# A change to a kernel

A Trainium2 kernel in raw Bass. Each change is traced through the code before it is run; then its result is given, and at the end why.

## The inputs

From the reference program:

~~~python
D_MODEL = 1024
BATCH = 1
SEQ = 1024
DEPTH = 2
DEC_BATCH = 8
DEC_SEQ = 8
PAST_LEN = 4096
PAGE_SIZE = 128
HEAD_DIM = 64
A_HEADS = 8
A_KV_HEADS = 2
A_GROUP = A_HEADS // A_KV_HEADS
A_WINDOW = 128
A_Q = A_HEADS * HEAD_DIM
A_KV = A_KV_HEADS * HEAD_DIM
B_WIDTH = D_MODEL // 2
CONV_WIDTH = 3
C_WIDTH = D_MODEL // 2
POOL_WINDOWS = (2, 4, 8, 16)
C_GROUPS = len(POOL_WINDOWS)
C_GROUP_WIDTH = C_WIDTH // C_GROUPS
POOL_MAX = max(POOL_WINDOWS)
D_HEADS = 8
D_QKV = D_HEADS * HEAD_DIM
D_BRANCHES = ((128, 1), (512, 4), (2048, 16))
D_WINDOW_MAX = max(w for w, _ in D_BRANCHES)
EVEN_IN = A_Q + 2 * A_KV + 3 * B_WIDTH
EVEN_MIX = A_Q + B_WIDTH
ODD_IN = C_WIDTH + 3 * D_QKV
ODD_MIX = C_WIDTH + D_QKV
D_MLP = 4 * D_MODEL
N_EVEN = (DEPTH + 1) // 2
N_ODD = DEPTH // 2
DEEPNORM_ALPHA = (2 * DEPTH) ** 0.25
DEEPNORM_BETA = (8 * DEPTH) ** -0.25
LN_EPS = 1e-5
kernel_name = "hybrid_swa_conv_pool_dilated_step"
~~~

The reference program's inputs, by name, type and shape:

~~~text
x_prompt: float32 [1, 1024, 1024]
x_sample: float32 [8, 8, 1024]
cache_a_k: float32 [1, 8, 128, 2, 64]
cache_a_v: float32 [1, 8, 128, 2, 64]
state_b_conv: float32 [1, 8, 2, 512]
state_c_pool: float32 [1, 8, 15, 512]
cache_d_k: float32 [1, 8, 2048, 8, 64]
cache_d_v: float32 [1, 8, 2048, 8, 64]
even_w_in: float32 [1, 1024, 2304]
even_b_in: float32 [1, 2304]
a_sinks: float32 [1, 8]
b_conv_w: float32 [1, 3, 512]
even_w_out: float32 [1, 1024, 1024]
even_b_out: float32 [1, 1024]
odd_w_in: float32 [1, 1024, 2048]
odd_b_in: float32 [1, 2048]
c_w_group: float32 [1, 4, 128, 128]
c_scale: float32 [1, 512]
odd_w_out: float32 [1, 1024, 1024]
odd_b_out: float32 [1, 1024]
mlp_w1: float32 [2, 1024, 4096]
mlp_w2: float32 [2, 4096, 1024]
ln1_g: float32 [2, 1024]
ln1_b: float32 [2, 1024]
ln2_g: float32 [2, 1024]
ln2_b: float32 [2, 1024]
~~~

## The kernel

This version passes the check below. Parts that the changes do not touch are left out, as marked.

~~~python
import numpy as np
import concourse.bass as bass
from concourse import mybir
from contextlib import ExitStack
P = 128
D_MODEL, SEQ, DEC_BATCH, DEC_SEQ = 1024, 1024, 8, 8
NS = DEC_BATCH * DEC_SEQ
NT = SEQ + NS
KC = D_MODEL // P
HD = 64
A_HEADS, A_WINDOW = 8, 128
B_WIDTH, CONV_W = 512, 3
D_HEADS = 8
D_BRANCHES = ((128, 1), (512, 4), (2048, 16))
D_WINDOW = 2048
POOL_WINDOWS = (2, 4, 8, 16)
POOL_HIST = 15
ALPHA = float(4 ** 0.25)
EPS = 1e-5
QSCALE = HD ** -0.5
NEG = -1.0e30
N_HB = 8
GROUP = ((0, 384), (384, 384), (768, 320))
TILE_COLS = P
N_TILES = 9
EVEN_IN, EVEN_OUT, MLP_TILES, ODD_IN, ODD_OUT = 18, 8, 64, 16, 8
T_EIN = 0
T_EOUT = T_EIN + EVEN_IN
T_MLP = (T_EOUT + EVEN_OUT, T_EOUT + EVEN_OUT + MLP_TILES + ODD_IN + ODD_OUT)
T_OIN = T_MLP[0] + MLP_TILES
T_OOUT = T_OIN + ODD_IN
W_TILES = T_MLP[1] + MLP_TILES
NSLOT = 4
NRAW = 2
C_EBIN = 0
C_CONV = C_EBIN + EVEN_IN
C_EBOUT = C_CONV + CONV_W * 4
C_OBIN = C_EBOUT + KC
C_CSCALE = C_OBIN + ODD_IN
C_OBOUT = C_CSCALE + 4
C_LNG = C_OBOUT + KC
C_LNB = C_LNG + 4 * KC
N_COLS = C_LNB + 4 * KC
U_EIN = 0
U_EOUT = U_EIN + 3 * EVEN_IN
U_MLP = (U_EOUT + 3 * EVEN_OUT, U_EOUT + 3 * EVEN_OUT + N_HB * 24 + 3 * ODD_IN + 12 + 3 * ODD_OUT)
U_OIN = U_MLP[0] + N_HB * 24
U_OOUT = U_OIN + 3 * ODD_IN + 12
H_UNITS = 12 * N_HB
XS_IN, XS_MIX0, XS_LN0, XS_LN1, XS_MIX1, XS_LN2 = 0, 3, 6, 30, 54, 57
XS_LN = (XS_LN0, XS_LN1, XS_LN2)
NB_D = 10
KEYS_D = NB_D * P + NS
COPY_PARTS = 12
JOBS_D = 8 * D_HEADS
PER_SEQ = JOBS_D // DEC_BATCH
N_JOBS_A = 17
def unit_done_ein(t):
    s, j = divmod(t, 4)
    return U_EIN + 12 * s + (8 + j + 1 if s < 4 else 4 + j + 1)
def build(nc, io):
    F32, F32R = mybir.dt.float32, mybir.dt.float32r
    ALU, ACT, AX = mybir.AluOpType, mybir.ActivationFunctionType, mybir.AxisListType
    ctx = ExitStack()
    with ctx:
        place = [nc.sbuf_base + (-nc.sbuf_base) % 64]
        def at(name, shape, dtype, offset):
            return nc.alloc_sbuf_tensor_at(name, shape, dtype, offset=offset)
        def room(nbytes):
            o = place[0]
            place[0] += -(-nbytes // 64) * 64
            return o
        def small(name, shape):
            n = 4
            for s in shape[1:]:
                n *= s
            return at(name, shape, F32, room(n))
        R = KC * NT * 4
        o_xr, o_hr, o_xs = room(R), room(R), room(2 * R)
        o_ws, o_wr, o_scr = room(NSLOT * 8192), room(NRAW * 4096), room(18432)
        X = at("X", [P, KC, NT], F32, o_xr)
        XS = at("XS", [P, 2, KC, NT], F32R, o_xs)
        HID = at("HID", [P, 2, 4, NT], F32R, o_hr)
        Y = at("Y", [P, KC, NT], F32, o_hr)
        WS = at("WS", [P, NSLOT, 2, 1024], F32R, o_ws)
        WR = at("WR", [P, NRAW, 1024], F32, o_wr)
        ZN = at("ZN", [P, 3, 1024], F32, o_scr)
        RT = at("RT", [P, 2, 384], F32, o_scr + 12288)
        ST = at("ST", [P, 2, 384], F32, o_scr + 15360)
        q = o_xr
        KTA = at("KTA", [P, NT], F32, q)
        VA = at("VA", [P, N_TILES, P], F32, q + 4352)
        CB = at("CB", [P, 2 + SEQ], F32, q + 8960)
        CV = at("CV", [P, NT], F32, q + 8960 + 4160)
        HT = at("HT", [P, NT], F32, q + 8960 + 4160 + 4352)
        KCT = at("KCT", [P, DEC_BATCH, P], F32, q + 21824)
        VCA = at("VCA", [P, DEC_BATCH, P], F32, q + 25920)
        KCA = at("KCA", [P, DEC_BATCH, P], F32, o_hr + R // 2)
        BAS = at("BAS", [P, 4, 192], F32, q + 30016)
        QS = at("QS", [P, DEC_BATCH, 4, DEC_SEQ], F32, q + 33088)
        SMA = at("SMA", [P, 4, 256], F32, o_scr)
        PTA = at("PTA", [P, 8, P], F32, o_scr + 4096)
        OTA = at("OTA", [P, 4, P], F32, o_scr + 8192)
        BA = at("BA", [P, 2, 4, 256], F32, o_scr + 10240)
        VT0 = at("VT0", [P, 2, 384], F32, o_scr)
        KTD = at("KTD", [P, 4, NT], F32, o_xr)
        VD = at("VD", [P, 8, 512], F32, o_xr + R // 2)
        PA = at("PA", [P, 16 + SEQ], F32, o_scr)
        PB = at("PB", [P, 16 + SEQ], F32, o_scr + 4160)
        PO = at("PO", [P, NT], F32, o_scr + 8320)
        SA = at("SA", [P, DEC_BATCH, 23], F32, o_scr + 12672)
        SB = at("SB", [P, DEC_BATCH, 23], F32, o_scr + 13408)
        VT1 = at("VT1", [P, 2, 384], F32, o_scr + 14144)
        TH = at("TH", [P, 2, SEQ], F32, o_xs)
        SMD = at("SMD", [P, 2, SEQ], F32, o_xs + 8192)
        PTD = at("PTD", [P, 2, 8, P], F32, o_xs + 16384)
        OTD = at("OTD", [P, 8, P], F32, o_xs + 24576)
        KCD = at("KCD", [P, NB_D, 512], F32, o_xs + 28672)
        VCD = at("VCD", [P, NB_D, 512], F32, o_xs + 49152)
        KTC = at("KTC", [P, 4, 512], F32, o_wr)
        SMS = at("SMS", [P, KEYS_D], F32, o_scr)
        PTS = at("PTS", [P, NB_D + 1, P], F32, o_scr + 5376)
        BS = at("BS", [P, KEYS_D], F32, o_scr + 11008)
        BNEW = at("BNEW", [P, DEC_BATCH, NS], F32, o_scr + 16384)
        QBD = at("QBD", [P, 2, 4, 32], F32, o_xr + 33792)
        IDN = small("IDN", [P, P])
        COLS = small("COLS", [P, N_COLS])
        SINK = small("SINK", [P, 12])
        RC = small("RC", [P, 4, 16])
        CS = small("CS", [P, 4, DEC_BATCH, 2 + DEC_SEQ])
        BCO = small("BCO", [P, 4, 2])
        KN = small("KN", [NS, 512])
        VN = small("VN", [NS, 512])
        US = small("US", [P, 4, DEC_BATCH, POOL_HIST + DEC_SEQ])
        UO = small("UO", [P, 4, POOL_HIST])
        BNS = small("BNS", [P, 12])
        MV = small("MV", [P, 2])
        VE = small("VE", [P, 1])
        SD = small("SD", [P, 1])
        RS = small("RS", [P, 1])
        NW = small("NW", [P, 1])
        MX = small("MX", [P, 2, 4])
        MXS = small("MXS", [P, 3])
        NM = small("NM", [P, 2, 4])
        DS = small("DS", [P, 4])
        ES = small("ES", [P, 4])
        SUM = small("SUM", [P, 2, 4])
        RD = small("RD", [P, 2, 4])
        GW = small("GW", [P, 4, P])
        assert place[0] <= nc.sbuf_top, (place[0], nc.sbuf_top)
        PS = ctx.enter_context(nc.psum_tensor("PS", [P, 8, 512], F32))
        FT = PS[:, 0:2, :].rearrange("p a b -> p (a b)")
        def bank(b, n=512):
            return PS[:, b, 0:n]
        def sem(name):
            return ctx.enter_context(nc.semaphore(name))
# ... lines 157 to 175 left out
        sd_mm, sd_max, sd_exp, ptd_mm, ptd_evac = sem("sd_mm"), sem("sd_max"), sem("sd_exp"), sem("ptd_mm"), sem("ptd_evac")
        od_mm, od_evac = sem("od_mm"), sem("od_evac")
        ks_in, vs_in, bs_in = sem("ks_in"), sem("vs_in"), sem("bs_in")
        ktc_mm, ktc_evac, qbd_ready, ss_mm, ss_max, ss_exp, ss_prob = (
            sem("ktc_mm"), sem("ktc_evac"), sem("qbd_ready"), sem("ss_mm"), sem("ss_max"), sem("ss_exp"), sem("ss_prob"))
        pts_mm, pts_evac, os_mm, os_evac = sem("pts_mm"), sem("pts_evac"), sem("os_mm"), sem("os_evac")
# ... lines 182 to 184 left out
        def col(i, n=P):
            return COLS[0:n, i:i + 1]
        def tile_rows(t):
            return NS if t == N_TILES - 1 else P
        def job_a(n):
            qb, half = divmod(n, 2)
            if n == N_JOBS_A - 1:
                return 192, 2, 0
            return (P, 1, 0) if qb == 0 else (2 * P, 2, (qb - 1) * P)
        def pieces_d(m):
            nk = m % 8 + 1
            return [(k, min(4, nk - k)) for k in range(0, nk, 4)]
        piece_base = [0]
# ... lines 198 to 200 left out
        PIECES_S = (4, 4, 2)
# ... lines 202 to 204 left out
            def weight(t, first=0):
                if t >= NRAW:
                    sp.wait_ge(w_split, t - NRAW + 1)
                sp.dma_start(WR[:, t % NRAW, :], io["w"][t, :, :]).then_inc(w_in[t % NRAW], 16)
            def weight_loop(i, t0, j):
                t = 8 * i + (t0 + j)
                sp.wait_ge(w_split, t - NRAW + 1)
                sp.dma_start(WR[:, (t0 + j) % NRAW, :],
                             io["w"][bass.ds(t, 1), :, :].rearrange("a p n -> (a p) n")).then_inc(w_in[(t0 + j) % NRAW], 16)
# ... lines 214 to 252 left out
            def load_cache(dst, name, b, done):
                far = io[name][b, :, :].rearrange("(a s) f -> a s f", s=16)
                sp.dma_start(dst[:, 0:8, :], far[:, 0:8, :]).then_inc(done, 16)
                for r in range(4):
                    sp.dma_start(dst[32 * r:32 * r + 32, 8:10, :], far[96:128, 8 + 2 * r:10 + 2 * r, :]).then_inc(done, 16)
# ... lines 258 to 308 left out
            def split(t, slot, raw):
                pool.wait_ge(w_in[raw], 16 * (t // NRAW + 1))
                pool.tensor_copy(WS[:, slot, 0, :], WR[:, raw, :]).then_inc(w_hi, 1)
            def rest(slot, raw, hi):
                pool.wait_ge(w_hi, hi)
                pool.tensor_tensor(WS[:, slot, 1, :], WR[:, raw, :], WS[:, slot, 0, :].bitcast(F32),
                                   ALU.subtract).then_inc(w_split, 1)
            def one(t):
                split(t, t % NSLOT, t % NRAW)
                rest(t % NSLOT, t % NRAW, t + 1)
# ... lines 319 to 359 left out
        def _(act):
# ... lines 361 to 372 left out
            def split_high(stage, src):
                for g, (c0, gw) in enumerate(GROUP):
                    if stage == 0:
                        act.wait_ge(x_in[g], 16)
                    act.activation(XS[:, 0, :, c0:c0 + gw], src[:, :, c0:c0 + gw], ACT.Copy).then_inc(x_hi, 1)
# ... lines 378 to 398 left out
            def v_evac(n, g, dst, last):
                act.wait_ge(vt_mm, n + 1)
                b = PS[:, 4 + n % 2, 0:384].rearrange("p (t f) -> p t f", t=3)
                if g < 2:
                    act.activation(dst, b, ACT.Copy).then_inc(vt_evac, 1)
                else:
                    act.activation(dst, b[:, 0:2, :], ACT.Copy)
                    act.activation(last, b[0:NS, 2, :], ACT.Copy).then_inc(vt_evac, 1)
# ... lines 407 to 416 left out
            def a_exp(n):
                w, nk, k0 = job_a(n)
                act.wait_ge(sa_max, n + 1)
                act.activation(ES[:, :], DS[:, :], ACT.Exp)
                for c in range(4):
                    ins = act.activation(SMA[:, c, 0:w], SMA[:, c, 0:w], ACT.Exp, bias=NM[:, 0, c:c + 1],
                                         accum_out=SUM[:, 0, c:c + 1])
                ins.then_inc(sa_exp, 1)
            def a_pt(n):
                w, nk, k0 = job_a(n)
                act.wait_ge(pta_mm, n + 1)
                src = PS[:, 2:4, :].rearrange("p a (b f) -> p (a b) f", f=P)
                if n < N_JOBS_A - 1:
                    act.activation(PTA[:, 0:4 * nk, :], src[:, 0:4 * nk, :], ACT.Copy).then_inc(pta_evac, 1)
                else:
                    act.activation(PTA[:, 0:4, :], src[:, 0:4, :], ACT.Copy)
                    act.activation(PTA[0:NS, 4:8, :], src[0:NS, 4:8, :], ACT.Copy).then_inc(pta_evac, 1)
            def a_out(qb):
                act.wait_ge(ota_mm, qb + 1)
                act.activation(Y[:, 0:4, qb * P:qb * P + P], PS[:, 5, :].rearrange("p (c f) -> p c f", c=4),
                               ACT.Copy).then_inc(ota_evac, 1)
            for n in range(N_JOBS_A):
                a_exp(n)
# ... lines 440 to 442 left out
            for quad in range(2):
                act.wait_ge(ota_mm, 9)
                for bb in range(4):
                    b = 4 * quad + bb
                    ins = act.activation(Y[:, 0:4, SEQ + 8 * b:SEQ + 8 * b + 8],
                                         PS[:, 5, P * quad + 32 * bb:P * quad + 32 * bb + 32].rearrange("p (c i) -> p c i", c=4),
                                         ACT.Copy)
                ins.then_inc(ota_evac, 1)
            act.wait_ge(ota_evac, 10)
            act.wait_ge(p_evac, U_EOUT)
            split_high(1, Y)
            def hidden_super(l, i, weave, copy):
                for g, (c0, gw) in enumerate(GROUP):
                    for j in range(4):
                        u = 4 * g + j
                        n = 12 * i + (H_UNITS * l + u)
                        act.wait_ge(h_mm, n + 1)
                        act.activation(RT[:, u % 2, 0:gw], bank(4 + u % 2, gw), ACT.Relu).then_inc(h_evac, 1)
                        act.wait_ge(h_evac, n + 1)
                        if not (isinstance(n, int) and n < 2):
                            act.wait_ge(hid_ready, n - 1)
                        act.activation(ST[:, u % 2, 0:gw], RT[:, u % 2, 0:gw], ACT.Square).then_inc(h_sq, 1)
                        act.wait_ge(h_sq, n + 1)
                        act.activation(HID[:, 0, j, c0:c0 + gw], ST[:, u % 2, 0:gw], ACT.Copy).then_inc(hid_hi, 1)
                        cache_copy(*copy, u)
                        if weave is not None and g < 2:
                            ln_weave(weave, 3 + g, j)
            def cache_copy(name, out, b, part):
                n = (D_WINDOW - DEC_SEQ) // COPY_PARTS
                if isinstance(b, int):
                    src, dst = io[name][b:b + 1], io[out][b:b + 1]
                else:
                    src, dst = io[name][bass.ds(b, 1)], io[out][bass.ds(b, 1)]
                src = src[:, DEC_SEQ + n * part:DEC_SEQ + n * (part + 1), :].rearrange("a s f -> a (s f)")
                dst = dst[:, n * part:n * (part + 1), :].rearrange("a s f -> a (s f)")
                act.dma_start(dst.rearrange("a (k f) -> (a k) f", k=16),
                              src.rearrange("a (k f) -> (a k) f", k=16)).then_inc(copied, 16)
            def mlp(l, name, out):
                for g in range(3):
                    for j in range(4):
                        ln_weave(2 * l, g, j)
                hidden_super(l, 0, 2 * l, (name, out, N_HB - 1))
                with act.Fori(0, N_HB - 1) as i:
                    hidden_super(l, i + 1, None, (name, out, i))
                for g in range(3):
                    for j in range(4):
                        ln_weave(2 * l + 1, g, j)
# ... lines 490 to 497 left out
            act.wait_ge(kn_mm, 2)
            act.activation(KN[:, :], PS[0:NS, 3, :], ACT.Copy).then_inc(kn_evac, 1)
            def d_exp(m):
                w = P * (m % 8 + 1)
                act.wait_ge(sd_max, m + 1)
                act.activation(SMD[:, m % 2, 0:w], SMD[:, m % 2, 0:w], ACT.Exp, bias=NM[:, m % 2, 0:1],
                               accum_out=SUM[:, m % 2, 0:1]).then_inc(sd_exp, 1)
            def q_block_diag(b):
                s = b % 2
                act.activation(QBD[0:HD, s, :, 0:DEC_SEQ], Y[0:HD, 4:8, SEQ + 8 * b:SEQ + 8 * b + 8], ACT.Copy)
                act.activation(QBD[HD:P, s, :, DEC_SEQ:2 * DEC_SEQ], Y[HD:P, 4:8, SEQ + 8 * b:SEQ + 8 * b + 8],
                               ACT.Copy).then_inc(qbd_ready, 1)
            act.wait_ge(qbd_zero, 1)
            q_block_diag(0)
            d_exp(0)
            for m in range(JOBS_D):
                for e, (k, nk) in enumerate(pieces_d(m)):
                    n = piece_base[m] + e
                    act.wait_ge(ptd_mm, n + 1)
                    act.activation(PTD[:, m % 2, k:k + nk, :], PS[:, 2 + n % 2, 0:nk * P].rearrange("p (b f) -> p b f", f=P),
                                   ACT.Copy).then_inc(ptd_evac, 1)
                if m + 1 < JOBS_D:
                    d_exp(m + 1)
                b, step = divmod(m, PER_SEQ)
                if step == 6:
                    act.wait_ge(ss_max, b + 1)
                    act.activation(SMS[:, :], SMS[:, :], ACT.Exp, bias=NM[:, 0, 1:2], accum_out=SUM[:, 0, 1:2])\
                       .then_inc(ss_exp, 1)
                if step == 7:
                    if b + 1 < DEC_BATCH:
                        q_block_diag(b + 1)
                    for e, nb in enumerate(PIECES_S):
                        act.wait_ge(pts_mm, 3 * b + e + 1)
                        pb = PS[:, 6 + e % 2, :].rearrange("p (b f) -> p b f", f=P)
                        ins = act.activation(PTS[:, 4 * e:4 * e + nb, :], pb[:, 0:nb, :], ACT.Copy)
                        if e == 2:
                            ins = act.activation(PTS[0:NS, NB_D, :], pb[0:NS, 2, :], ACT.Copy)
                        ins.then_inc(pts_evac, 1)
                if m % 16 == 15:
                    for e in range(2):
                        n = piece_base[m + 1] - 2 + e
                        act.wait_ge(ptd_mm, n + 1)
                        act.activation(Y[:, 4 + m // 16, 512 * e:512 * e + 512], bank(2 + n % 2), ACT.Copy)\
                           .then_inc(ptd_evac, 1)
            act.wait_ge(ptd_evac, piece_base[JOBS_D])
            act.wait_ge(os_evac, DEC_BATCH)
            split_high(2, Y)
            mlp(1, "cache_d_v", "d_vs")
# ... lines 546 to 549 left out
        def _(dve):
            links = [0]
            def link(ins):
                links[0] += 1
                ins.then_inc(dve_link, 1)
                dve.wait_ge(dve_link, links[0])
            def split_low(stage, src):
                for g, (c0, gw) in enumerate(GROUP):
                    dve.wait_ge(x_hi, 3 * stage + g + 1)
                    dve.tensor_tensor(XS[:, 1, :, c0:c0 + gw], src[:, :, c0:c0 + gw],
                                      XS[:, 0, :, c0:c0 + gw].bitcast(F32), ALU.subtract).then_inc(x_split, 1)
# ... lines 561 to 591 left out
            def taken(u):
                return bank(6 + u % 2)
# ... lines 594 to 720 left out
            def hidden_low(l, i, weave):
                for g, (c0, gw) in enumerate(GROUP):
                    for j in range(4):
                        u = 4 * g + j
                        dve.wait_ge(hid_hi, 12 * i + (H_UNITS * l + u + 1))
                        dve.tensor_tensor(HID[:, 1, j, c0:c0 + gw], ST[:, u % 2, 0:gw],
                                          HID[:, 0, j, c0:c0 + gw].bitcast(F32), ALU.subtract).then_inc(hid_ready, 1)
                        if weave is not None and g < 2:
                            ln_weave(weave, 3 + g, j)
            def down_super(l, i, weave):
                for g, (c0, gw) in enumerate(GROUP):
                    for m in range(8):
                        v = 8 * g + m
                        dve.wait_ge(p_mm, 24 * i + (U_MLP[l] + v + 1))
                        dve.tensor_tensor(X[:, m, c0:c0 + gw], X[:, m, c0:c0 + gw], taken(v)[:, 0:gw],
                                          ALU.add).then_inc(p_evac, 1)
                        if weave is not None and m % 2 == 1:
                            ln_weave(weave, g, m // 2)
            def mlp(l):
                hidden_low(l, 0, 2 * l)
                dve.wait_ge(x_scaled, 48 * l + 24)
                with dve.Fori(0, N_HB - 1) as i:
                    down_super(l, i, None)
                    hidden_low(l, i + 1, None)
                down_super(l, N_HB - 1, 2 * l + 1)
# ... lines 746 to 748 left out
            def oin_evac(s, g, j, u):
# ... lines 750 to 761 left out
                elif s == 2:
                    if g == 0 and j == 0:
                        dve.wait_ge(spilled, 48)
                    dve.tensor_scalar(KTD[:, j, c0:c0 + gw], ps, bias, None, ALU.add).then_inc(p_evac, 1)
                else:
                    dve.tensor_scalar(VT1[:, (4 * g + j) % 2, 0:gw], ps, bias, None, ALU.add).then_inc(p_evac, 1)
# ... lines 768 to 791 left out
            def group_evac(c, u0):
                for g, (c0, gw) in enumerate(GROUP):
                    dve.wait_ge(p_mm, u0 + g + 1)
                    dve.tensor_scalar(Y[:, c, c0:c0 + gw], taken(u0 + g)[:, 0:gw], col(C_CSCALE + c), None, ALU.mult)\
                       .then_inc(p_evac, 1)
# ... lines 797 to 812 left out
            def d_scores(m):
                h, qb = divmod(m, 8)
                w = P * (qb + 1)
                if qb == 0:
                    dve.wait_ge(th_in[h % 2], 16 * (h // 2 + 1))
                dve.wait_ge(sd_mm, m + 1)
                s = PS[:, 0:2, :].rearrange("p a b -> p (a b)")
                link(dve.tensor_tensor_reduce(out=SMD[:, m % 2, 0:w], in0=s[:, 0:w], in1=TH[:, h % 2, SEQ - w:SEQ],
                                              scale=1.0, scalar=NEG, op0=ALU.add, op1=ALU.max,
                                              accum_out=MX[:, m % 2, 0:1]))
                dve.tensor_scalar(NM[:, m % 2, 0:1], MX[:, m % 2, 0:1], -1.0, None, ALU.mult).then_inc(sd_max, 1)
            def d_output(m):
                h, qb = divmod(m, 8)
                dve.wait_ge(sd_exp, m + 1)
                link(dve.reciprocal(RD[:, m % 2, 0:1], SUM[:, m % 2, 0:1]))
                dve.wait_ge(od_mm, m + 1)
                if m % 16 == 0 and m:
                    dve.wait_ge(ptd_mm, piece_base[m])
                dve.tensor_scalar(OTD[:, qb, (h % 2) * HD:(h % 2) * HD + HD], PS[:, 4, 0:HD],
                                  RD[:, m % 2, 0:1], None, ALU.mult).then_inc(od_evac, 1)
            def s_take(b, p):
                if p and p % 4 == 0:
                    s_scores(b, p // 4 - 1)
                if p < 12:
                    e, c = divmod(p, 4)
                    n = 12 * b + p
                    nb = PIECES_S[e]
                    dve.wait_ge(ktc_mm, n + 1)
                    dve.tensor_copy(KTC[:, n % 4, 0:nb * P], bank(6, nb * P)).then_inc(ktc_evac, 1)
            def s_scores(b, e):
                k0, k1 = 512 * e, min(512 * e + 512, KEYS_D)
                if e == 2:
                    link(dve.tensor_copy(BS[:, NB_D * P:], BNEW[:, b, :]))
                dve.wait_ge(ss_mm, 3 * b + e + 1)
                dve.tensor_tensor_reduce(out=SMS[:, k0:k1], in0=bank(5, k1 - k0), in1=BS[:, k0:k1], scale=1.0,
                                         scalar=MXS[:, e - 1:e] if e else NEG, op0=ALU.add, op1=ALU.max,
                                         accum_out=MXS[:, e:e + 1]).then_inc(ss_taken, 1)
                dve.wait_ge(ss_taken, 3 * b + e + 1)
                if e == 2:
                    dve.tensor_scalar(NM[:, 0, 1:2], MXS[:, 2:3], -1.0, None, ALU.mult).then_inc(ss_max, 1)
            def s_probs(b):
                dve.wait_ge(ss_exp, b + 1)
                link(dve.reciprocal(RD[:, 0, 1:2], SUM[:, 0, 1:2]))
                dve.tensor_scalar(SMS[:, :], SMS[:, :], RD[:, 0, 1:2], None, ALU.mult).then_inc(ss_prob, 1)
            def s_output(b):
                dve.wait_ge(os_mm, b + 1)
                o = PS[:, 7, 0:P].rearrange("p (c r) -> p c r", c=4)
                dve.tensor_copy(Y[0:HD, 4:8, SEQ + 8 * b:SEQ + 8 * b + 8], o[0:HD, :, 0:DEC_SEQ])
                dve.tensor_copy(Y[HD:P, 4:8, SEQ + 8 * b:SEQ + 8 * b + 8], o[HD:P, :, DEC_SEQ:2 * DEC_SEQ]).then_inc(os_evac, 1)
            dve.memset(QBD[:, :, :, :], 0.0).then_inc(qbd_zero, 1)
            d_scores(0)
            dve.wait_ge(bs_in, 32)
            dve.wait_ge(w_split, T_OOUT + 4)
            for m in range(JOBS_D):
                b, step = divmod(m, PER_SEQ)
                if m + 1 < JOBS_D:
                    d_scores(m + 1)
                if step <= 6:
                    s_take(b, 2 * step)
                d_output(m)
                if step < 6:
                    s_take(b, 2 * step + 1)
                if step == 6:
                    s_probs(b)
                if step == 3 and b:
                    s_output(b - 1)
# ... lines 879 to 887 left out
        def _(pe):
            def product(out, slot, off, nk, src, g, done):
                c0, gw = GROUP[g]
                n = 0
                for k in range(nk):
                    for a, b in ((0, 0), (1, 0), (0, 1)):
                        last = pe.matmul(out[:, 0:gw], WS[:, slot, a, (off + k) * P:(off + k + 1) * P],
                                         src[:, b, k, c0:c0 + gw], start=(n == 0), stop=(n == 3 * nk - 1))
                        n += 1
                last.then_inc(done, 1)
            def unit(u, t, g):
                if g == 0:
                    pe.wait_ge(w_split, t + 1)
                if u >= 2:
                    pe.wait_ge(p_evac, u - 1)
                product(bank(6 + u % 2), t % NSLOT, 0, KC, XS, g, p_mm)
# ... lines 904 to 928 left out
            def v_transpose(n, src, gw):
                if n >= 2:
                    pe.wait_ge(vt_evac, n - 1)
                for tt in range(3):
                    r = min(P, gw - tt * P)
                    last = pe.transpose(PS[0:r, 4 + n % 2, tt * P:tt * P + P], src[:, tt * P:tt * P + r], IDN[:, :])
                last.then_inc(vt_mm, 1)
# ... lines 936 to 950 left out
            pe.wait_ge(vt_evac, 3)
            pe.transpose(PS[0:NS, 4, 0:P], KTA[:, SEQ:NT], IDN[:, :]).then_inc(kn_mm, 1)
            def a_scores(n):
                w, nk, k0 = job_a(n)
# ... lines 955 to 1018 left out
            def a_out(qb):
                pe.wait_ge(oa_evac, 2 * qb + 2)
                if qb:
                    pe.wait_ge(ota_evac, qb)
                for c in range(4):
                    last = pe.transpose(PS[:, 5, c * P:c * P + P], OTA[:, c, :], IDN[:, :])
                last.then_inc(ota_mm, 1)
            def a_slot(v):
                n = v // 2
                if v % 2 == 0:
                    if n:
                        a_values(n - 1)
                    a_scores(n)
                else:
                    a_transpose(n)
                    if n >= 2 and n % 2 == 0:
                        a_out(n // 2 - 1)
# ... lines 1036 to 1053 left out
            def out_projection(l, t0, u0, xs):
                done = [u0 + 12 + 4 * g + 4 for g in range(3)]
                for s in range(2):
                    for g in range(3):
                        if s == 0:
                            pe.wait_ge(x_split, xs + g + 1)
                        for j in range(4):
                            unit(u0 + 12 * s + 4 * g + j, t0 + 4 * s + j, g)
                            if s == 1:
                                ln_weave(2 * l, g, j, done)
                return done
# ... lines 1065 to 1094 left out
            def mlp(l, done):
                hidden_super(l, 0, 2 * l, done)
                with pe.Fori(0, N_HB - 1) as i:
                    down_super(l, i, None)
                    hidden_super(l, i + 1, None, None)
                return down_super(l, N_HB - 1, 2 * l + 1)
            pe.wait_ge(ota_evac, 10)
            done = mlp(0, out_projection(0, T_EOUT, U_EOUT, XS_MIX0))
            def group_product(c, u0):
                pe.wait_ge(po_ready, c + 1)
                for g, (c0, gw) in enumerate(GROUP):
                    pe.wait_ge(p_evac, u0 + g - 1)
                    pe.matmul(bank(6 + (u0 + g) % 2, gw), GW[:, c, :], PO[:, c0:c0 + gw],
                              start=True, stop=True).then_inc(p_mm, 1)
            for s in range(4):
                for g in range(3):
# ... lines 1111 to 1132 left out
            def d_scores(m):
                h, qb = divmod(m, 8)
                w = P * (qb + 1)
                lo = (h % 2) * HD
                if m:
                    pe.wait_ge(sd_max, m)
                for k0 in range(0, w, 512):
                    kw = min(512, w - k0)
                    last = pe.matmul(bank(k0 // 512, kw), Y[lo:lo + HD, 4 + h // 2, qb * P:qb * P + P],
                                     KTD[lo:lo + HD, h // 2, k0:k0 + kw], start=True, stop=True)
                last.then_inc(sd_mm, 1)
            def d_transpose(m):
                pe.wait_ge(sd_exp, m + 1)
                for e, (k, nk) in enumerate(pieces_d(m)):
                    n = piece_base[m] + e
                    if n >= 2:
                        pe.wait_ge(ptd_evac, n - 1)
                    for kb in range(nk):
                        last = pe.transpose(PS[:, 2 + n % 2, kb * P:kb * P + P], SMD[:, m % 2, (k + kb) * P:(k + kb + 1) * P],
                                            IDN[:, :])
                    last.then_inc(ptd_mm, 1)
            def d_values(m):
                h, qb = divmod(m, 8)
                pe.wait_ge(ptd_evac, piece_base[m] + len(pieces_d(m)))
                if m:
                    pe.wait_ge(od_evac, m)
                for kb in range(qb + 1):
                    last = pe.matmul(PS[:, 4, 0:HD], PTD[:, m % 2, kb, :], VD[:, kb, h * HD:h * HD + HD],
                                     start=(kb == 0), stop=(kb == qb))
                last.then_inc(od_mm, 1)
            def s_keys(b, p):
                e, c = divmod(p, 4)
                if p == 0:
                    pe.wait_ge(ks_in, 80 * (b + 1))
                    if b:
                        pe.wait_ge(pts_evac, 3 * b)
                if 12 * b + p:
                    pe.wait_ge(ktc_evac, 12 * b + p)
                for i in range(PIECES_S[e]):
                    last = pe.transpose(PS[:, 6, i * P:i * P + P], KCD[:, 4 * e + i, c * P:c * P + P], IDN[:, :])
                last.then_inc(ktc_mm, 1)
            def s_scores(b, p):
                e, c = divmod(p, 4)
                n = 12 * b + p
                pe.wait_ge(ktc_evac, n + 1)
                if p == 0:
                    pe.wait_ge(qbd_ready, b + 1)
                if c == 0 and 3 * b + e:
                    pe.wait_ge(ss_taken, 3 * b + e)
                rows = slice(32 * c, 32 * c + 32)
                kw = PIECES_S[e] * P
                last = pe.matmul(PS[rows, 5, 0:kw], QBD[:, b % 2, c, :], KTC[:, n % 4, 0:kw], start=True, stop=True)
                if e == 2:
                    last = pe.matmul(PS[rows, 5, kw:kw + NS], QBD[:, b % 2, c, :], KTD[:, c, SEQ:NT], start=True, stop=True)
                if c == 3:
                    last.then_inc(ss_mm, 1)
            def s_step(b, p):
                if p:
                    s_scores(b, p - 1)
                if p < 12:
                    s_keys(b, p)
            def s_transpose(b, e):
                if e == 0:
                    pe.wait_ge(ss_prob, b + 1)
                    if b:
                        pe.wait_ge(os_evac, b)
                if e == 2:
                    pe.wait_ge(pts_evac, 3 * b + 1)
                for i in range(PIECES_S[e]):
                    last = pe.transpose(PS[:, 6 + e % 2, i * P:i * P + P], SMS[:, (4 * e + i) * P:(4 * e + i + 1) * P],
                                        IDN[:, :])
                if e == 2:
                    last = pe.transpose(PS[0:NS, 6, 2 * P:3 * P], SMS[:, NB_D * P:], IDN[:, :])
                last.then_inc(pts_mm, 1)
            def s_values(b, c):
                if c == 0:
                    pe.wait_ge(pts_evac, 3 * b + 3)
                    pe.wait_ge(vs_in, 80 * (b + 1))
                o = PS[:, 7, 32 * c:32 * c + 16]
                for i in range(NB_D):
                    pe.matmul(o, VCD[:, i, c * P:c * P + P], PTS[:, i, 32 * c:32 * c + 16], start=(i == 0), stop=False)
                last = pe.matmul(o, VN[:, c * P:c * P + P], PTS[0:NS, NB_D, 32 * c:32 * c + 16], start=False, stop=True)
                if c == 3:
                    last.then_inc(os_mm, 1)
            pe.wait_ge(p_evac, U_OOUT)
            pe.wait_ge(kn_evac, 2)
            pe.wait_ge(vt_evac, 15)
            d_scores(0)
            for m in range(JOBS_D):
                b, step = divmod(m, PER_SEQ)
                d_transpose(m)
                if m + 1 < JOBS_D:
                    d_scores(m + 1)
                if step <= 6:
                    s_step(b, 2 * step)
                else:
                    s_transpose(b, 0)
                    s_transpose(b, 1)
                d_values(m)
                if step < 6:
                    s_step(b, 2 * step + 1)
                elif step == 7:
                    s_transpose(b, 2)
                if step < 4 and b:
                    s_values(b - 1, step)
                if m % 16 == 15:
                    pe.wait_ge(od_evac, m + 1)
                    for e in range(2):
                        n = piece_base[m + 1] - 2 + e
                        pe.wait_ge(ptd_evac, n - 1)
                        for t in range(4):
                            last = pe.transpose(PS[:, 2 + n % 2, t * P:t * P + P], OTD[:, 4 * e + t, :], IDN[:, :])
                        last.then_inc(ptd_mm, 1)
            for c in range(4):
                s_values(DEC_BATCH - 1, c)
            pe.wait_ge(os_evac, DEC_BATCH)
            done = mlp(1, out_projection(1, T_OOUT, U_OOUT, XS_MIX1))
            for phase in (3, 4):
                for j in range(4):
                    ln_weave(3, phase, j, done)
def slopes(n):
    return 2.0 ** (-8.0 * np.arange(1, n + 1) / n)
def dilated(dist):
    n = sum(((dist >= 0) & (dist <= w) & (dist % d == 0)).astype(np.float64) for w, d in D_BRANCHES)
    return np.where(n > 0, np.log(np.maximum(n, 1)), NEG)
# ... lines 1258 to 1281 left out
    rows = np.zeros((NB_D, P), int)
    for blk in range(8):
        rows[blk] = 16 * p + blk
# ... lines 1285 to 1288 left out
    nb, ni = np.arange(NS)[None, :] // 8, np.arange(NS)[None, :] % 8
# ... lines 1290 to 1294 left out
def kernel(x_prompt, x_sample, cache_a_k, cache_a_v, state_b_conv, state_c_pool, cache_d_k, cache_d_v,
# ... lines 1296 to 1300 left out
    A = np.asarray
    B = DEC_BATCH
    def features(a):
        a = A(a).reshape(-1, a.shape[-1])
        return a.T.reshape(a.shape[1] // P, P, a.shape[0]).transpose(1, 0, 2)
    def in_tiles(w):
        w = A(w)
        n = w.shape[1] // P
        return w.reshape(KC, P, n, P).transpose(2, 1, 0, 3).reshape(n, P, 1024)
    def down_tiles(w):
        return A(w).reshape(4, P, 4, 2, P).transpose(2, 1, 3, 0, 4).reshape(4, P, 1024)
# ... lines 1312 to 1317 left out
    def mlp_tiles(l):
        return [t for h in range(N_HB) for t in (in_tiles(w1[l][:, 512 * h:512 * h + 512]),
                                                 down_tiles(w2[l][512 * h:512 * h + 512]))]
# ... lines 1321 to 1323 left out
    def columns(*vs):
        return [A(v).reshape(-1, P).T for v in vs]
# ... lines 1326 to 1332 left out
    ins = dict(tables())
# ... lines 1334 to 1339 left out
    ins = {k: np.ascontiguousarray(v) for k, v in ins.items()}
# ... lines 1341 to 1345 left out
    io = {k: nc.dram_tensor("in_" + k, v.shape, F32, kind="ExternalInput").ap() for k, v in ins.items()}
    io.update({k: nc.dram_tensor("out_" + k, v, F32, kind="ExternalOutput").ap() for k, v in outs.items()})
    io["spill"] = nc.dram_tensor("spill", (P, KC, NT), F32, kind="Internal").ap()
# ... lines 1349 to 1351 left out
    def tokens(a):
        return a.transpose(2, 1, 0).reshape(a.shape[2], -1)
# ... lines 1354 to 1363 left out
~~~

## The check

Each version is built for the chip and then run in the instruction-level simulator with its race detector on. The run must end, and the outputs must be finite and agree with the reference within bounds. A version can fail by a data race, a semaphore race, a deadlock, NaN or inf, wrong values, a read of memory that it has not written, or a refusal by the build. The simulator fills memory that was never written with NaN and refuses most reads of bytes that still belong to an earlier tile. The race detector takes semaphore waits and drains, with what follows from them, as order. Queue order serves between TensorE's matmuls and transposes, except in the row-tile case below; on another engine it does not order a compute instruction's write after an earlier compute instruction's read, whatever the distance. It also counts as data races, when nothing orders them, two engines on one PSUM bank and 32-partition quadrant, reads included; two matmuls from different row tiles of one tiling mode into one bank and quadrant; and two Pool instructions in which different Q7 cores both read or both write the same 16 partitions, the cores being counted from each operand's start partition. A wait on an engine's compute instruction covers its earlier compute instructions. Most reads of SBUF or PSUM bytes last written under another tensor's name are refused, padding included.

## Change 1, to the kernel above

~~~diff
--- before.py
+++ after.py
@@ -507,18 +507,29 @@
                 act.activation(QBD[0:HD, s, :, 0:DEC_SEQ], Y[0:HD, 4:8, SEQ + 8 * b:SEQ + 8 * b + 8], ACT.Copy)
                 act.activation(QBD[HD:P, s, :, DEC_SEQ:2 * DEC_SEQ], Y[HD:P, 4:8, SEQ + 8 * b:SEQ + 8 * b + 8],
                                ACT.Copy).then_inc(qbd_ready, 1)
+            def s_pt(b, e):
+                nb = PIECES_S[e]
+                act.wait_ge(pts_mm, 3 * b + e + 1)
+                pb = PS[:, 7, :].rearrange("p (b f) -> p b f", f=P)
+                ins = act.activation(PTS[:, 4 * e:4 * e + nb, :], pb[:, 0:nb, :], ACT.Copy)
+                if e == 2:
+                    ins = act.activation(PTS[0:NS, NB_D, :], pb[0:NS, 2, :], ACT.Copy)
+                ins.then_inc(pts_evac, 1)
             act.wait_ge(qbd_zero, 1)
             q_block_diag(0)
             d_exp(0)
+            d_exp(1)
             for m in range(JOBS_D):
                 for e, (k, nk) in enumerate(pieces_d(m)):
                     n = piece_base[m] + e
                     act.wait_ge(ptd_mm, n + 1)
-                    act.activation(PTD[:, m % 2, k:k + nk, :], PS[:, 2 + n % 2, 0:nk * P].rearrange("p (b f) -> p b f", f=P),
+                    act.activation(PTD[:, m % 2, k:k + nk, :], PS[:, 4, 0:nk * P].rearrange("p (b f) -> p b f", f=P),
                                    ACT.Copy).then_inc(ptd_evac, 1)
-                if m + 1 < JOBS_D:
-                    d_exp(m + 1)
+                if m + 2 < JOBS_D:
+                    d_exp(m + 2)
                 b, step = divmod(m, PER_SEQ)
+                if step == 0 and b:
+                    s_pt(b - 1, 2)
                 if step == 6:
                     act.wait_ge(ss_max, b + 1)
                     act.activation(SMS[:, :], SMS[:, :], ACT.Exp, bias=NM[:, 0, 1:2], accum_out=SUM[:, 0, 1:2])\
@@ -526,19 +537,15 @@
                 if step == 7:
                     if b + 1 < DEC_BATCH:
                         q_block_diag(b + 1)
-                    for e, nb in enumerate(PIECES_S):
-                        act.wait_ge(pts_mm, 3 * b + e + 1)
-                        pb = PS[:, 6 + e % 2, :].rearrange("p (b f) -> p b f", f=P)
-                        ins = act.activation(PTS[:, 4 * e:4 * e + nb, :], pb[:, 0:nb, :], ACT.Copy)
-                        if e == 2:
-                            ins = act.activation(PTS[0:NS, NB_D, :], pb[0:NS, 2, :], ACT.Copy)
-                        ins.then_inc(pts_evac, 1)
+                    s_pt(b, 0)
+                    s_pt(b, 1)
                 if m % 16 == 15:
                     for e in range(2):
                         n = piece_base[m + 1] - 2 + e
                         act.wait_ge(ptd_mm, n + 1)
-                        act.activation(Y[:, 4 + m // 16, 512 * e:512 * e + 512], bank(2 + n % 2), ACT.Copy)\
+                        act.activation(Y[:, 4 + m // 16, 512 * e:512 * e + 512], bank(4), ACT.Copy)\
                            .then_inc(ptd_evac, 1)
+            s_pt(DEC_BATCH - 1, 2)
             act.wait_ge(ptd_evac, piece_base[JOBS_D])
             act.wait_ge(os_evac, DEC_BATCH)
             split_high(2, Y)
@@ -815,20 +822,23 @@
                 w = P * (qb + 1)
                 if qb == 0:
                     dve.wait_ge(th_in[h % 2], 16 * (h // 2 + 1))
+                if m >= 2:
+                    dve.wait_ge(ptd_mm, piece_base[m - 2] + len(pieces_d(m - 2)))
                 dve.wait_ge(sd_mm, m + 1)
-                s = PS[:, 0:2, :].rearrange("p a b -> p (a b)")
+                s = PS[:, 2 * (m % 2):2 * (m % 2) + 2, :].rearrange("p a b -> p (a b)")
                 link(dve.tensor_tensor_reduce(out=SMD[:, m % 2, 0:w], in0=s[:, 0:w], in1=TH[:, h % 2, SEQ - w:SEQ],
                                               scale=1.0, scalar=NEG, op0=ALU.add, op1=ALU.max,
                                               accum_out=MX[:, m % 2, 0:1]))
                 dve.tensor_scalar(NM[:, m % 2, 0:1], MX[:, m % 2, 0:1], -1.0, None, ALU.mult).then_inc(sd_max, 1)
+            def d_sum(m):
+                dve.wait_ge(sd_exp, m + 1)
+                link(dve.reciprocal(RD[:, m % 2, 0:1], SUM[:, m % 2, 0:1]))
             def d_output(m):
                 h, qb = divmod(m, 8)
-                dve.wait_ge(sd_exp, m + 1)
-                link(dve.reciprocal(RD[:, m % 2, 0:1], SUM[:, m % 2, 0:1]))
                 dve.wait_ge(od_mm, m + 1)
                 if m % 16 == 0 and m:
                     dve.wait_ge(ptd_mm, piece_base[m])
-                dve.tensor_scalar(OTD[:, qb, (h % 2) * HD:(h % 2) * HD + HD], PS[:, 4, 0:HD],
+                dve.tensor_scalar(OTD[:, qb, (h % 2) * HD:(h % 2) * HD + HD], PS[:, 5, 0:HD],
                                   RD[:, m % 2, 0:1], None, ALU.mult).then_inc(od_evac, 1)
             def s_take(b, p):
                 if p and p % 4 == 0:
@@ -838,13 +848,13 @@
                     n = 12 * b + p
                     nb = PIECES_S[e]
                     dve.wait_ge(ktc_mm, n + 1)
-                    dve.tensor_copy(KTC[:, n % 4, 0:nb * P], bank(6, nb * P)).then_inc(ktc_evac, 1)
+                    dve.tensor_copy(KTC[:, n % 4, 0:nb * P], bank(7, nb * P)).then_inc(ktc_evac, 1)
             def s_scores(b, e):
                 k0, k1 = 512 * e, min(512 * e + 512, KEYS_D)
                 if e == 2:
                     link(dve.tensor_copy(BS[:, NB_D * P:], BNEW[:, b, :]))
                 dve.wait_ge(ss_mm, 3 * b + e + 1)
-                dve.tensor_tensor_reduce(out=SMS[:, k0:k1], in0=bank(5, k1 - k0), in1=BS[:, k0:k1], scale=1.0,
+                dve.tensor_tensor_reduce(out=SMS[:, k0:k1], in0=bank(6, k1 - k0), in1=BS[:, k0:k1], scale=1.0,
                                          scalar=MXS[:, e - 1:e] if e else NEG, op0=ALU.add, op1=ALU.max,
                                          accum_out=MXS[:, e:e + 1]).then_inc(ss_taken, 1)
                 dve.wait_ge(ss_taken, 3 * b + e + 1)
@@ -856,22 +866,24 @@
                 dve.tensor_scalar(SMS[:, :], SMS[:, :], RD[:, 0, 1:2], None, ALU.mult).then_inc(ss_prob, 1)
             def s_output(b):
                 dve.wait_ge(os_mm, b + 1)
-                o = PS[:, 7, 0:P].rearrange("p (c r) -> p c r", c=4)
+                o = PS[:, 5, P:2 * P].rearrange("p (c r) -> p c r", c=4)
                 dve.tensor_copy(Y[0:HD, 4:8, SEQ + 8 * b:SEQ + 8 * b + 8], o[0:HD, :, 0:DEC_SEQ])
                 dve.tensor_copy(Y[HD:P, 4:8, SEQ + 8 * b:SEQ + 8 * b + 8], o[HD:P, :, DEC_SEQ:2 * DEC_SEQ]).then_inc(os_evac, 1)
             dve.memset(QBD[:, :, :, :], 0.0).then_inc(qbd_zero, 1)
             d_scores(0)
+            d_scores(1)
             dve.wait_ge(bs_in, 32)
             dve.wait_ge(w_split, T_OOUT + 4)
             for m in range(JOBS_D):
                 b, step = divmod(m, PER_SEQ)
-                if m + 1 < JOBS_D:
-                    d_scores(m + 1)
                 if step <= 6:
                     s_take(b, 2 * step)
-                d_output(m)
+                d_sum(m)
+                if m + 2 < JOBS_D:
+                    d_scores(m + 2)
                 if step < 6:
                     s_take(b, 2 * step + 1)
+                d_output(m)
                 if step == 6:
                     s_probs(b)
                 if step == 3 and b:
@@ -1134,21 +1146,23 @@
                 h, qb = divmod(m, 8)
                 w = P * (qb + 1)
                 lo = (h % 2) * HD
-                if m:
-                    pe.wait_ge(sd_max, m)
+                if m >= 2:
+                    pe.wait_ge(sd_max, m - 1)
                 for k0 in range(0, w, 512):
                     kw = min(512, w - k0)
-                    last = pe.matmul(bank(k0 // 512, kw), Y[lo:lo + HD, 4 + h // 2, qb * P:qb * P + P],
+                    last = pe.matmul(bank(2 * (m % 2) + k0 // 512, kw), Y[lo:lo + HD, 4 + h // 2, qb * P:qb * P + P],
                                      KTD[lo:lo + HD, h // 2, k0:k0 + kw], start=True, stop=True)
                 last.then_inc(sd_mm, 1)
-            def d_transpose(m):
+            def d_transpose(m, part):
                 pe.wait_ge(sd_exp, m + 1)
                 for e, (k, nk) in enumerate(pieces_d(m)):
+                    if e != part:
+                        continue
                     n = piece_base[m] + e
-                    if n >= 2:
-                        pe.wait_ge(ptd_evac, n - 1)
+                    if n:
+                        pe.wait_ge(ptd_evac, n)
                     for kb in range(nk):
-                        last = pe.transpose(PS[:, 2 + n % 2, kb * P:kb * P + P], SMD[:, m % 2, (k + kb) * P:(k + kb + 1) * P],
+                        last = pe.transpose(PS[:, 4, kb * P:kb * P + P], SMD[:, m % 2, (k + kb) * P:(k + kb + 1) * P],
                                             IDN[:, :])
                     last.then_inc(ptd_mm, 1)
             def d_values(m):
@@ -1156,8 +1170,10 @@
                 pe.wait_ge(ptd_evac, piece_base[m] + len(pieces_d(m)))
                 if m:
                     pe.wait_ge(od_evac, m)
+                if m % PER_SEQ == 4 and m > PER_SEQ:
+                    pe.wait_ge(os_evac, m // PER_SEQ)
                 for kb in range(qb + 1):
-                    last = pe.matmul(PS[:, 4, 0:HD], PTD[:, m % 2, kb, :], VD[:, kb, h * HD:h * HD + HD],
+                    last = pe.matmul(PS[:, 5, 0:HD], PTD[:, m % 2, kb, :], VD[:, kb, h * HD:h * HD + HD],
                                      start=(kb == 0), stop=(kb == qb))
                 last.then_inc(od_mm, 1)
             def s_keys(b, p):
@@ -1169,7 +1185,7 @@
                 if 12 * b + p:
                     pe.wait_ge(ktc_evac, 12 * b + p)
                 for i in range(PIECES_S[e]):
-                    last = pe.transpose(PS[:, 6, i * P:i * P + P], KCD[:, 4 * e + i, c * P:c * P + P], IDN[:, :])
+                    last = pe.transpose(PS[:, 7, i * P:i * P + P], KCD[:, 4 * e + i, c * P:c * P + P], IDN[:, :])
                 last.then_inc(ktc_mm, 1)
             def s_scores(b, p):
                 e, c = divmod(p, 4)
@@ -1181,9 +1197,9 @@
                     pe.wait_ge(ss_taken, 3 * b + e)
                 rows = slice(32 * c, 32 * c + 32)
                 kw = PIECES_S[e] * P
-                last = pe.matmul(PS[rows, 5, 0:kw], QBD[:, b % 2, c, :], KTC[:, n % 4, 0:kw], start=True, stop=True)
+                last = pe.matmul(PS[rows, 6, 0:kw], QBD[:, b % 2, c, :], KTC[:, n % 4, 0:kw], start=True, stop=True)
                 if e == 2:
-                    last = pe.matmul(PS[rows, 5, kw:kw + NS], QBD[:, b % 2, c, :], KTD[:, c, SEQ:NT], start=True, stop=True)
+                    last = pe.matmul(PS[rows, 6, kw:kw + NS], QBD[:, b % 2, c, :], KTD[:, c, SEQ:NT], start=True, stop=True)
                 if c == 3:
                     last.then_inc(ss_mm, 1)
             def s_step(b, p):
@@ -1194,21 +1210,20 @@
             def s_transpose(b, e):
                 if e == 0:
                     pe.wait_ge(ss_prob, b + 1)
-                    if b:
-                        pe.wait_ge(os_evac, b)
-                if e == 2:
-                    pe.wait_ge(pts_evac, 3 * b + 1)
+                else:
+                    pe.wait_ge(pts_evac, 3 * b + e)
                 for i in range(PIECES_S[e]):
-                    last = pe.transpose(PS[:, 6 + e % 2, i * P:i * P + P], SMS[:, (4 * e + i) * P:(4 * e + i + 1) * P],
+                    last = pe.transpose(PS[:, 7, i * P:i * P + P], SMS[:, (4 * e + i) * P:(4 * e + i + 1) * P],
                                         IDN[:, :])
                 if e == 2:
-                    last = pe.transpose(PS[0:NS, 6, 2 * P:3 * P], SMS[:, NB_D * P:], IDN[:, :])
+                    last = pe.transpose(PS[0:NS, 7, 2 * P:3 * P], SMS[:, NB_D * P:], IDN[:, :])
                 last.then_inc(pts_mm, 1)
             def s_values(b, c):
                 if c == 0:
                     pe.wait_ge(pts_evac, 3 * b + 3)
                     pe.wait_ge(vs_in, 80 * (b + 1))
-                o = PS[:, 7, 32 * c:32 * c + 16]
+                pe.wait_ge(od_evac, min(JOBS_D, PER_SEQ * (b + 1) + c))
+                o = PS[:, 5, P + 32 * c:P + 32 * c + 16]
                 for i in range(NB_D):
                     pe.matmul(o, VCD[:, i, c * P:c * P + P], PTS[:, i, 32 * c:32 * c + 16], start=(i == 0), stop=False)
                 last = pe.matmul(o, VN[:, c * P:c * P + P], PTS[0:NS, NB_D, 32 * c:32 * c + 16], start=False, stop=True)
@@ -1218,31 +1233,35 @@
             pe.wait_ge(kn_evac, 2)
             pe.wait_ge(vt_evac, 15)
             d_scores(0)
+            d_scores(1)
             for m in range(JOBS_D):
                 b, step = divmod(m, PER_SEQ)
-                d_transpose(m)
-                if m + 1 < JOBS_D:
-                    d_scores(m + 1)
-                if step <= 6:
+                d_transpose(m, 0)
+                if m + 2 < JOBS_D:
+                    d_scores(m + 2)
+                if step == 7:
+                    s_transpose(b, 0)
+                else:
+                    if step == 0 and b:
+                        s_transpose(b - 1, 2)
                     s_step(b, 2 * step)
-                else:
-                    s_transpose(b, 0)
+                d_transpose(m, 1)
+                if step == 7:
                     s_transpose(b, 1)
-                d_values(m)
-                if step < 6:
+                elif step < 6:
                     s_step(b, 2 * step + 1)
-                elif step == 7:
-                    s_transpose(b, 2)
                 if step < 4 and b:
                     s_values(b - 1, step)
+                d_values(m)
                 if m % 16 == 15:
                     pe.wait_ge(od_evac, m + 1)
                     for e in range(2):
                         n = piece_base[m + 1] - 2 + e
-                        pe.wait_ge(ptd_evac, n - 1)
+                        pe.wait_ge(ptd_evac, n)
                         for t in range(4):
-                            last = pe.transpose(PS[:, 2 + n % 2, t * P:t * P + P], OTD[:, 4 * e + t, :], IDN[:, :])
+                            last = pe.transpose(PS[:, 4, t * P:t * P + P], OTD[:, 4 * e + t, :], IDN[:, :])
                         last.then_inc(ptd_mm, 1)
+            s_transpose(DEC_BATCH - 1, 2)
             for c in range(4):
                 s_values(DEC_BATCH - 1, c)
             pe.wait_ge(os_evac, DEC_BATCH)
~~~

### Trace

1. The diff, hunk by hunk.
- ACT: `s_pt(b, e)` is new and reads PSUM bank 7 into PTS. `d_exp(1)` joins the prologue, and the PTD evacuation reads bank 4. `d_exp(m + 2)` replaces `d_exp(m + 1)`. `s_pt(b - 1, 2)` comes at step 0, `s_pt(b, 0)` and `s_pt(b, 1)` at step 7. OTD evacuation reads bank 4, and a tail `s_pt(7, 2)` is added.
- DVE: `d_scores` gains a `ptd_mm` wait and banks 2*(m%2) and +1. `d_sum` is split off `d_output`, which now reads bank 5. `s_take` reads bank 7, `s_scores` bank 6, `s_output` bank 5 columns 128:256. The loop order becomes s_take(even), d_sum(m), d_scores(m+2), s_take(odd), d_output(m).
- PE: `d_scores` waits `sd_max >= m-1`. `d_transpose(m, part)` uses bank 4 and waits `ptd_evac >= n`. `d_values` uses bank 5 with an added `os_evac` wait. Keys go to bank 7, scores to bank 6, PTS transposes to bank 7, and `s_values` to bank 5 with an `od_evac` wait. The loop is reordered, with `s_transpose(b - 1, 2)` at step 0.

2. Double-buffered score banks. For m=2, PE writes bank 0 after `sd_max >= 1`, so DVE has read job 0. For m=3 it writes bank 2 after `sd_max >= 2`. For m=63 it writes banks 2 and 3 after 62, which covers job 61. At the h change, m=8 uses rows 64:128 in bank 0, and job 6 used rows 0:64 there. The wait `sd_max >= 7` separates the two row tiles. First use of banks 2 and 3 follows `kn_evac >= 2`.

3. SMD, NM and SUM slots. DVE d_scores(2) waits `ptd_mm >= piece_base[0] + 1`, so PE has read SMD slot 0. Those transposes waited `sd_exp >= 1`, so ACT has finished with NM slot 0 as well. SUM slot 0 is read by `d_sum(0)`, whose link completes before d_scores(2) raises `sd_max`, and d_exp(2) waits for that. RD slot 0 is read in d_output(0). The link in d_sum(1) covers that read before d_sum(2) writes the slot.

4. Bank 4. Piece n waits `ptd_evac >= n`, so every earlier piece has been evacuated. For m=7 there are two pieces, and the second waits for the first. ACT evacuates piece 0 with no need of piece 1. The OTD transposes after m=15 also wait `ptd_evac >= n`. PTD slot m%2 is rewritten only after transposes that PE issued behind d_values(m-2). The Trainium skill says matmuls complete in program order, so that wait covers the reads.

5. Bank 7 for sequence 0. Keys p waits `ktc_evac >= p`, and s_scores(0, 11) at step 6 waits `ktc_evac >= 12`. `s_transpose(0, 0)` at m=7 is therefore clear of DVE reads. `s_transpose(0, 1)` waits `pts_evac >= 1`. Bank 6 keeps its `ss_taken` waits, and the operands are legal fp32 PSUM reads by ACT and DVE.

6. First trips for progress, m=0.
- PE: d_transpose(0,0) needs `sd_exp >= 1`, d_scores(2) needs `sd_max >= 1`, and s_step(0,0) has no `pts_evac` wait because b=0.
- DVE: s_take(0,0) gets `ktc_mm` 1, then d_sum(0), then d_scores(2).
- ACT: piece 0, then d_exp(2) waiting `sd_max >= 3`, which arrives.
Nothing closes a cycle.

7. Trip m=6. DVE runs s_take(0,12), which takes the last scores and raises `ss_max` to 1. It then runs d_sum(6), d_scores(8), d_output(6), and s_probs(0) waiting `ss_exp >= 1`. ACT runs d_exp(8), then the SMS exponential, so `ss_exp` becomes 1 and `ss_prob` follows.

8. Trip m=7. PE: d_transpose(7,0), d_scores(9), s_transpose(0,0), d_transpose(7,1), s_transpose(0,1) waiting `pts_evac >= 1`. ACT: both pieces, d_exp(9) waiting `sd_max >= 10`, q_block_diag(1), s_pt(0,0), s_pt(0,1). DVE: d_sum(7), d_scores(9), which brings `sd_max` to 10, then d_output(7). All of it completes, leaving `pts_evac` at 2, since `s_pt(0, 2)` has moved to ACT's m=8 trip.

9. Trip m=8 (b=1, step 0). Can each engine move?
- PE issues d_transpose(8,0). d_scores(10) waits `sd_max >= 9`, which is met. s_transpose(0,2) waits `pts_evac >= 2`, which is met. Then s_step(1,0) calls s_keys(1,0), where `if b: pe.wait_ge(pts_evac, 3 * b)` needs 3.
- ACT evacuates the single piece of job 8. `d_exp(m + 2)` is d_exp(10), which waits `sd_max >= 11`. Only after it comes `if step == 0 and b: s_pt(b - 1, 2)`, the sole source of the third `pts_evac`.
- DVE has run d_scores(0) to d_scores(9), so `sd_max` is 10. Its trip opens with `s_take(b, 2 * step)`, that is s_take(1,0), waiting `ktc_mm >= 13`. Sequence 0 gave 12 increments, and the thirteenth is s_keys(1,0) on PE. d_scores(10), which would raise `sd_max` to 11, stands behind that wait.

10. Is there another way out of the ring? `sd_max` is raised only in DVE d_scores, `pts_evac` only in s_pt, and `ktc_mm` only in s_keys. PE waits for ACT, ACT waits for DVE, and DVE waits for PE. Each wait sits ahead of the needed increment on an in-order stream, so timing cannot open it. In the old order DVE ran d_scores(m+1) before s_take, and all three pts evacuations came at step 7.

11. Remaining places. In bank 5, s_values(0, c) waits `od_evac >= 8+c`, and d_values(12) waits `os_evac >= 1`, which DVE raises at the end of m=11. Neither creates an earlier failure. The SP waits that reload TH, KCD and VCD are left out and do not bear on the ring.

12. Weighing. The accesses traced up to m=8 are ordered, and the three-engine cycle at m=8 is certain on every schedule. The riskiest reuse before it, SMD two jobs ahead, is closed by the new `ptd_mm` wait. The forecast is a hang during the first step of the second sequence.

Verdict before the run: it deadlocks (chance of passing: 2 in 100).

### Result

The version deadlocked.

~~~text
DeadlockException: Deadlock detected!
simulate(): machine quiescent with 19 timeline(s) still parked — deadlock:
  core 0 I-11905: parked on SemWait { wait: SyncWait { sync_type: semaphore, id: 176, ant_name: Some("pts_evac"), wait_mode: sem_ge_imm, wait_value: Some(3), wait_reg: None }, receive_overhead_ns: 12 }
  core 0 I-1979: parked on SemWait { wait: SyncWait { sync_type: semaphore, id: 159, ant_name: Some("sd_max"), wait_mode: sem_ge_imm, wait_value: Some(11), wait_reg: None }, receive_overhead_ns: 8 }
  core 0 I-396: parked on SemWait { wait: SyncWait { sync_type: semaphore, id: 177, ant_name: Some("os_mm"), wait_mode: sem_ge_imm, wait_value: Some(1), wait_reg: None }, receive_overhead_ns: 0 }
[cut]
~~~

## Trying a fix

Step 9 found this ring. The `pts_evac` wait for 3 is PE's in `s_keys(1, 0)`, and the `sd_max` wait for 11 is ACT's in `d_exp(10)`. The message is cut before DVE's `ktc_mm` wait. Raising `pts_evac` before `d_exp(10)` breaks the ring and keeps both buffers.

~~~diff
--- before.py
+++ after.py
@@ -526,9 +526,9 @@
                     act.activation(PTD[:, m % 2, k:k + nk, :], PS[:, 4, 0:nk * P].rearrange("p (b f) -> p b f", f=P),
                                    ACT.Copy).then_inc(ptd_evac, 1)
-                if m + 2 < JOBS_D:
-                    d_exp(m + 2)
                 b, step = divmod(m, PER_SEQ)
                 if step == 0 and b:
                     s_pt(b - 1, 2)
+                if m + 2 < JOBS_D:
+                    d_exp(m + 2)
                 if step == 6:
                     act.wait_ge(ss_max, b + 1)
~~~

At job 8 ACT evacuates the only PTD piece, then the third PTS piece, whose transpose needs only counts already reached. Keys, `s_take(1, 0)` and `d_scores(10)` then follow, and `d_exp(10)` gets its count. Every later step 0 also has one PTD piece, so no new ring appears. Banks 4, 5 and 7 keep their waits. The remaining risk is a left-out SP wait or a race that the hang hid. Chance of passing: 87 in 100.

The patched version passed the check.

The run confirms that the ring is gone and that nothing later in the program fails the check; the patched version was not run on a chip. The patch cures the fault and keeps the change. At step 0 from the second sequence on, `d_exp(m + 2)` now starts behind `s_pt(b - 1, 2)`. DVE's step 0 is another place: `d_sum(m)` and `d_scores(m + 2)` could go ahead of `s_take`, which no run tested. `d_sum(m)` would have to move too, since `d_exp(m + 2)` overwrites the SUM slot that it reads.

## Why change 1 failed

The deciding rule is that each engine takes its own stream in order, so no later increment passes a blocked wait. Before the change, DVE ran its next `d_scores` ahead of `s_take`, and ACT made all three PTS evacuations at step 7, so neither increment stood behind the next sequence's first keys. A chip would hang too: the Trainium skill names unsatisfiable semaphore waits as a cause of hangs (Debugging Trainium Hangs).

The trace in hindsight. The forecast was right, and steps 9 and 10 decided it: step 9 names the three waits, and step 10 rightly rules out timing as an exit. The counts after m=7 hold when recounted. Step 11 says, without the lines, that the left-out SP waits do not bear on the ring; the message agrees, since PE is past its wait for `ks_in` when it parks in `s_keys`. The printed `os_mm` wait for 1 is not part of the ring: only `s_values(0, 3)` would raise that count, and it stands behind PE's blocked wait. DVE reaches its own `os_mm` wait only at m=11, so the parked one must come from left-out lines. That DVE is parked on `ktc_mm` is read from the code, since the printed part of the message does not show it. The failing run did not reach the later accesses. The patched version keeps the same bank layout and passed, so the hang hid no second fault that the check reports.

To carry over. When evacuations are deferred into the next trip and score jobs are run two ahead, write out each engine's wait order for the first trip of the next sequence. Check that the deferred increment does not stand behind a wait whose own source needs that increment through another engine.
